# Multi-layer network of feed-forward, attention and recurrent mixers, float32

A Trainium2 kernel in raw Bass, and a series of changes to it. Each change is traced through the code, then its result is given.

The kernel builds one instruction list per engine through `Lane` objects. Each call returns a token of semaphore and count, and later calls pass such tokens as waits; the scalar, vector and Pool lanes also wait on their own previous operation. Weights arrive by DMA in the `NSLOT` = 6 slots of the ring, and, where its `split` is set, `stream` splits them into a rounded high part and a low remainder, so that each such product becomes three matmuls. Eight PSUM banks circulate through the deque `banks`, and `free` records the tokens that the next user of a bank must wait for. Activations move through `xT` in transposed form, through `arena` as scratch space, and through `h` and `hc` as residual streams.

## The inputs

The reference program's inputs, by name, type and shape:

~~~text
x: float32 [1, 256, 1024]
ffn1_norm: float32 [2, 1024]
ffn1_w_gate: float32 [2, 1024, 2816]
ffn1_w_up: float32 [2, 1024, 2816]
ffn1_w_down: float32 [2, 2816, 1024]
mix_norm: float32 [2, 1024]
w_in: float32 [2, 1024, 3792]
forget_bias: float32 [2, 8]
a_q_norm: float32 [2, 64]
a_k_norm: float32 [2, 64]
b_q_norm: float32 [2, 64]
b_k_norm: float32 [2, 64]
c_q_norm: float32 [2, 64]
c_k_norm: float32 [2, 64]
w_out: float32 [2, 1024, 1024]
ffn2_norm: float32 [2, 1024]
ffn2_w_gate: float32 [2, 1024, 2816]
ffn2_w_up: float32 [2, 1024, 2816]
ffn2_w_down: float32 [2, 2816, 1024]
c_2: float32 [1, 1024]
ctx_2: float32 [1, 256, 1024]
c_ctx_2: float32 [1024]
w_mod_2: float32 [2, 1024, 6144]
b_mod_2: float32 [2, 6144]
norm_g_2: float32 [2, 4, 1024]
ffn_w_up_2: float32 [2, 1024, 5632]
ffn_conv_w_2: float32 [2, 3, 3, 2816]
ffn_conv_b_2: float32 [2, 2816]
ffn_w_down_2: float32 [2, 2816, 1024]
ev_w_in_2: float32 [1, 1024, 3632]
ev_b_gates_2: float32 [1, 16]
ev_conv_w_2: float32 [1, 3, 1024]
ev_conv_b_2: float32 [1, 1024]
ev_gla_w2_2: float32 [1, 2, 16, 256]
ev_gla_b_2: float32 [1, 2, 256]
ev_head_g_2: float32 [1, 1024]
ev_w_out_2: float32 [1, 1024, 1024]
rw_mu_2: float32 [1, 6, 1024]
rw_w_rkv_2: float32 [1, 3, 1024, 1024]
rw_w_o_2: float32 [1, 1024, 1024]
rw_w0_2: float32 [1, 2, 1024]
rw_w1_2: float32 [1, 2, 1024, 64]
rw_w2_2: float32 [1, 2, 64, 1024]
rw_a0_2: float32 [1, 1024]
rw_a1_2: float32 [1, 1024, 64]
rw_a2_2: float32 [1, 64, 1024]
rw_g1_2: float32 [1, 1024, 128]
rw_g2_2: float32 [1, 128, 1024]
rw_kvec_2: float32 [1, 3, 1024]
rw_lnx_2: float32 [1, 2, 1024]
~~~

## The kernel

This version passes the check below. Parts that the changes do not touch are left out, as marked.

~~~python
from contextlib import ExitStack
from collections import deque
import numpy as np
import concourse.bass as bass
from concourse import mybir
F32 = mybir.dt.float32
F32R = mybir.dt.float32r
ALU = mybir.AluOpType
ACT = mybir.ActivationFunctionType
AX = mybir.AxisListType
STAGE = "all"
WS = 2048
NSLOT = 6
NH1 = 38
E05 = float(np.exp(np.float64(-0.5)))
class Lane:
    def __init__(self, sem, chained):
        self.sem, self.n, self.ops, self.chained = sem, 0, [], chained
    def __call__(self, fn, *after):
        waits = list(after)
        if self.chained and self.n:
            waits.append((self.sem, self.n))
        self.n += 1
        self.ops.append((waits, fn, self.sem, 1))
        return (self.sem, self.n)
    @property
    def last(self):
        return (self.sem, self.n)
# ... lines 29 to 48 left out
    def __init__(self, ap):
        self.ap, self.after = ap, []
def program(nc, dr, out):
    ctx = ExitStack()
    with ctx:
        def sb(name, shape):
            return ctx.enter_context(nc.sbuf_tensor(name, shape, F32))
        def sem(name):
            return ctx.enter_context(nc.semaphore(name))
        T = Lane(sem("pe_done"), False)
        A = Lane(sem("act_done"), True)
        D = Lane(sem("dve_done"), True)
        G = Lane(sem("pool_done"), True)
        S = Lane(None, False)
        psum = ctx.enter_context(nc.psum_tensor("psum", [128, 8, 512], F32))
        banks = deque(Bank(psum[:, i, :]) for i in range(8))
        def everyone():
            return [T.last, A.last, D.last] + ([G.last] if G.n else [])
        def free(b, *toks):
            b.after = list(toks)
            banks.append(b)
        te, ve, se, ge = nc.tensor, nc.vector, nc.scalar, nc.gpsimd
        def mms(specs, *after):
            def go():
                for o, l, r, a, z in specs:
                    last = te.matmul(o, l, r, start=a, stop=z)
                return last
            return T(go, *after)
        def trs(specs, *after):
            def go():
                for o, i in specs:
                    last = te.transpose(o, i, ident[0:i.shape[0], 0:i.shape[0]])
                return last
            return T(go, *after)
        def act(o, i, f, *after, bias=0.0, scale=1.0, acc=None):
            if acc is None:
                return A(lambda: se.activation(o, i, f, bias=bias, scale=scale), *after)
            return A(lambda: se.activation(o, i, f, bias=bias, scale=scale, accum_out=acc), *after)
        def acopy(o, i, *after, scale=1.0):
            return A(lambda: se.activation(o, i, ACT.Copy, scale=scale), *after)
        def tt(o, a, b, op, *after, on=None):
            if on is G:
                return G(lambda: ge.tensor_tensor(o, a, b, op), *after)
            return D(lambda: ve.tensor_tensor(o, a, b, op), *after)
        def tsc(o, a, s1, s2, op0, op1, *after):
            if op1 is None:
                return D(lambda: ve.tensor_scalar(o, a, s1, None, op0), *after)
            return D(lambda: ve.tensor_scalar(o, a, s1, s2, op0, op1), *after)
        def stt(o, a, s, b, op0, op1, *after):
            return D(lambda: ve.scalar_tensor_tensor(out=o, in0=a, scalar=s, in1=b, op0=op0, op1=op1), *after)
        def dcopy(o, i, *after):
            return D(lambda: ve.tensor_copy(o, i), *after)
        def red(o, i, op, *after):
            return D(lambda: ve.tensor_reduce(o, i, AX.X, op), *after)
        def rsq(o, i, *after):
            t = D(lambda: ve.reciprocal(o, i), *after)
            return act(o, o, ACT.Sqrt, t)
        def recip(o, i, *after):
            return D(lambda: ve.reciprocal(o, i), *after)
        def dset(o, v, *after):
            return D(lambda: ve.memset(o, v), *after)
        turn = [0]
        def evac(o, i, *after, scale=None, bias=None):
            turn[0] ^= 1
            if turn[0]:
                if scale is None:
                    return acopy(o, i, *after)
                return act(o, i, ACT.Identity, *after, scale=scale, bias=bias if bias is not None else 0.0)
            if scale is None:
                return dcopy(o, i, *after)
            if bias is None:
                return tsc(o, i, scale, None, ALU.mult, None, *after)
            return tsc(o, i, scale, bias, ALU.mult, ALU.add, *after)
        base = (nc.sbuf_base + 31) // 32 * 32
        RX = NSLOT * WS
# ... lines 124 to 127 left out
        def rounded(name, shape, at):
            return nc.alloc_sbuf_tensor_at(name, shape, F32R, offset=base + 4 * at)
        WL = rounded("ring_low", [128, NSLOT, WS], 0)
        XL = rounded("x_low", [128, 4096], RX)
        XH = rounded("x_high", [128, 4096], RX + AN)
        WH = [rounded(f"w_high{q}", [128, WS], RX + AN - WS * (q + 1)) for q in range(3)]
# ... lines 134 to 136 left out
        def wload(src):
            i, reader = slots.popleft()
            w = src.shape[-1]
            dst = ring[:, i, 0:w]
            slot_n[i] += 16
            S.ops.append(([reader], lambda: nc.sync.dma_start(dst, src), slot_sem[i], 16))
            return i, dst, (slot_sem[i], slot_n[i])
        def release(i, tok):
            slots.append((i, tok))
        load_n = [0]
        def load(dst, src, *after):
            s = sem(f"ld{load_n[0]}")
            load_n[0] += 1
            S.ops.append((list(after), lambda: nc.sync.dma_start(dst, src), s, 16))
            return (s, 16)
        def bc(ap, n):
            return ap.unsqueeze(2).to_broadcast([ap.shape[0], ap.shape[1], n])
        def bm(ap, n):
            return ap.unsqueeze(1).to_broadcast([ap.shape[0], n, ap.shape[1]])
        cst = sb("cst", [128, CN])
# ... lines 157 to 161 left out
        def cxb(name):
            o, w = COFF[name]
            return cx[:, o:o + w]
# ... lines 165 to 169 left out
        def P(name):
            o, w = POFF[name]
            return prm[:, o:o + w]
        ident = C("ident")
        h = sb("h", [128, 2, 1024])
        hc = sb("hc", [128, 2, 1024])
        t_x = load(h[:, :, :], dr["x"])
        t_ctx = load(hc[:, :, :], dr["ctx"])
        small = sb("small", [128, 256])
        eps = small[:, 255:256]
        for lane in (T, A, D, G):
            lane(lambda lane=lane: {id(T): te, id(A): se, id(D): ve, id(G): ge}[id(lane)].nop(), t_cst, t_prm, t_cx)
        junk_at = 0
        def norm_T(src, tiles, col0, scale, shift, ready, scratch):
            n = len(tiles)
            ss = small[:, 0:n]
            prev = [ready] if not isinstance(ready, list) else ready
            toks = []
            for j, t in enumerate(tiles):
                act(scratch[:, 0:1024], src[:, t, :], ACT.Square, prev, acc=small[:, j:j + 1])
            t0 = A.last
            tsc(small[:, 8:8 + n], ss, 1.0 / 1024, 1e-6, ALU.mult, ALU.add, t0, T.last)
            tr = rsq(small[:, 16:16 + n], small[:, 8:8 + n], D.last)
            for j, t in enumerate(tiles):
                toks.append(tsc(scratch[:, 1024 * (j + 1):1024 * (j + 2)], src[:, t, :], small[:, 16 + j:17 + j],
                                None, ALU.mult, None, tr))
            for k in range(8):
                b = banks.popleft()
                t = trs([(b.ap[:, 128 * j:128 * j + 128], scratch[:, 1024 * (j + 1) + 128 * k:1024 * (j + 1) + 128 * k + 128])
                         for j in range(n)], b.after, toks)
                e = evac(xT[:, k, col0:col0 + 128 * n], b.ap[:, 0:128 * n], t, scale=scale(k),
                         bias=None if shift is None else shift(k))
                free(b, e)
            return [A.last, D.last]
        def stream(srcs, split, fence, NB=3):
            items = []
            hfree = [fence] * NB
            def get(j):
                ahead = NB if split else 1
                while len(items) < min(j + ahead, len(srcs)):
                    n = len(items)
                    i, wt, tw = wload(srcs[n])
                    w = wt.shape[-1]
                    if not split:
                        items.append((i, [wt], tw))
                        continue
                    hi, lo = WH[n % NB][:, 0:w], WL[:, i, 0:w]
                    t = acopy(hi, wt, tw, hfree[n % NB])
                    t = tt(lo, wt, hi.bitcast(F32), ALU.subtract, t)
                    items.append((i, [hi, lo], t))
                return items[j][1], items[j][2]
            def done(j, tok):
                hfree[j % NB] = tok
                release(items[j][0], tok)
            return get, done
        def products(o, l, r, a, z):
            if len(l) == 1:
                return [(o, l[0], r[0], a, z)]
            return [(o, l[0], r[0], a, False), (o, l[0], r[1], False, False), (o, l[1], r[0], False, z)]
        def split_x(x, cols, fence):
            h3, l3 = [y[:, :].rearrange("p (k t) -> p k t", k=8) for y in (XH, XL)]
            for k in range(8):
                t = acopy(h3[:, k, 0:cols], x[:, k, 0:cols], fence)
                t = tt(l3[:, k, 0:cols], x[:, k, 0:cols], h3[:, k, 0:cols].bitcast(F32), ALU.subtract, t)
            return (lambda k, c: [h3[:, k, c], l3[:, k, c]]), t
        def proj_tok(lhs, KC, src, widths, tbs, ready, take, fence=None, NB=3, group=None):
            G4 = (KC + 3) // 4
            split = len(lhs(0, tbs[0])) == 2
            get, done = stream([src(n, g) for n in range(len(widths)) for g in range(G4)], split, fence, NB)
            m = 0
            gt = {0: group(0, 0, None) if group else None}
            used = {}
            for n, w in enumerate(widths):
                bs = [banks.popleft() for _ in tbs]
                for g in range(G4):
                    kc = min(4, KC - 4 * g)
                    wt, tw = get(m)
                    if group and m + 1 < G4 * len(widths):
                        gt[m + 1] = group(m + 1, (m + 1) % G4, used.get(m - 1))
                    for j, tb in enumerate(tbs):
                        sp = []
                        for k in range(kc):
                            sp += products(bs[j].ap[:, 0:w], lhs(4 * g + k, tb) if not group else lhs((m, k), tb),
                                           [y[:, k * w:(k + 1) * w] for y in wt], g == 0 and k == 0,
                                           4 * g + k == KC - 1)
                        t = mms(sp, tw, ready, gt.get(m), bs[j].after if g == 0 else None)
                        if g == G4 - 1:
                            free(bs[j], take(n, tb, bs[j].ap[:, 0:w], t))
                    done(m, t)
                    used[m] = t
                    m += 1
        def ffn(tok, w_gu, w_dn, ready, gate, take, fence):
            hT = arena[:, 0:22 * tok].rearrange("p (k t) -> p k t", k=22)
            xs, tx = split_x(xT, tok, ready)
            get, done = stream(w_gu, True, fence)
            c = slice(0, tok)
            late = None
            for f in range(22):
                wt, tw = get(f)
                bg, bu = banks.popleft(), banks.popleft()
                def half(b, o_, *after):
                    sp = []
                    for k in range(8):
                        sp += products(b.ap[:, 0:tok], [y[:, o_ + 128 * k:o_ + 128 * k + 128] for y in wt], xs(k, c),
                                       k == 0, k == 7)
                    return mms(sp, b.after, *after)
                tg = half(bg, 0, tw, tx)
                tu = half(bu, 1024)
                done(f, tu)
                tg2, rest = gate(f, bg.ap, bu.ap, hT, tg, tu)
                free(bg, tg2)
                if late:
                    free(late[1], late[0]())
                late = (rest, bu)
            free(late[1], late[0]())
            hh, hl = [y[:, 0:8 * tok].rearrange("p (q k t) -> p q k t", q=2, k=4) for y in (XH, XL)]
            start = T.last
            def group(m, g, after):
                kc = min(4, 22 - 4 * g)
                src_ = hT[:, 4 * g:4 * g + kc, :]
                t = acopy(hh[:, m % 2, 0:kc, :], src_, start, after, D.last)
                return tt(hl[:, m % 2, 0:kc, :], src_, hh[:, m % 2, 0:kc, :].bitcast(F32), ALU.subtract, t)
            def lhs(mk, tb):
                m, k = mk if isinstance(mk, tuple) else (0, 0)
                return [y[:, m % 2, k, 128 * tb:128 * tb + 128] for y in (hh, hl)]
            proj_tok(lhs, 22, lambda n, g: w_dn[n, g][:, 0:512 * min(4, 22 - 4 * g)],
                     [512, 512], list(range(tok // 128)), None, take, None, 3, group)
        def ffn1_layer(l, w):
            gcol = P("ng")[:, (w * 2 + l) * 8:(w * 2 + l) * 8 + 8]
            scr = arena[:, 0:3 * 1024]
            sil = arena[:, 22 * 256:22 * 256 + 1024].rearrange("p (a t) -> p a t", a=4)
            fence = everyone()
            ready = norm_T(h, [0, 1], 0, lambda k: gcol[:, k:k + 1], None, [t_x] + fence, scr)
            used = {}
            def gate(f, bg, bu, hT, tg, tu):
                s = sil[:, f % 4, :]
                ta = act(s, bg[:, 0:256], ACT.Silu, tg, used.get(f % 4), ready if f < 2 else None)
                def rest():
                    used[f % 4] = tt(hT[:, f, :], s, bu[:, 0:256], ALU.mult, ta, tu)
                    return used[f % 4]
                return ta, rest
            def take(n, tb, p, t):
                return stt(h[:, tb, 512 * n:512 * n + 512], p, 0.5, h[:, tb, 512 * n:512 * n + 512],
                           ALU.mult, ALU.add, t)
            nm = ("f1", "f2")[w - 0] if w < 2 else None
            ffn(256, [dr[nm + "_gu"][l, f] for f in range(22)], dr[nm + "_dn"][l], ready, gate, take, fence)
        def mixer1(l):
            o = [0]
            def ar(n):
                o[0] += n
                return arena[:, o[0] - n:o[0]]
            X = ar(5120)
            scr = X[:, 0:3072]
            ready = norm_T(h, [0, 1], 0, lambda k: P("ng")[:, (4 + l) * 8 + k:(4 + l) * 8 + k + 1], None,
                           everyone(), scr)
            PP = ar(2 * 3792).rearrange("p (b n) -> p b n", b=2)
            gn = ar(29 * 64)
            t_gn = load(gn, dr["hg"][l], everyone())
            widths = [512] * 7 + [208]
            def take(n, tb, p, t):
                w = widths[n]
                return evac(PP[:, tb, 512 * n:512 * n + w], p, t)
# ... lines 332 to 336 left out
            Y = ar(29 * 64 + 4 * 704)
# ... lines 338 to 371 left out
            HT = X.rearrange("p (a t) -> p a t", a=20)
# ... lines 373 to 395 left out
            RL = Y[:, 0:2048].rearrange("p (h t) -> p h t", h=8)
            wk = ar(256)
            for tb in range(2):
                N = 128 * (tb + 1)
                gate = D.last
                for j in range(4):
                    b = banks.popleft()
# ... lines 403 to 406 left out
                    free(b, act(RL[:, 2 * j0 + r:2 * j0 + r + 3:2, 0:N], b.ap.rearrange("p (a t) -> p a t", a=2)[:, :, 0:N],
                                ACT.Relu, t, gate))
                for j in range(8):
                    stt(wk[:, 0:N], RL[:, j, 0:N], wi[:, tb, j:j + 1], wk[:, 0:N] if j else cm[:, tb, 0:N],
                        ALU.mult, ALU.add, A.last)
                m8 = small[:, 200:208]
                for _ in range(8):
                    D(lambda N=N: ve.max(m8, wk[:, 0:N]))
                    D(lambda N=N: ve.match_replace(wk[:, 0:N], m8, wk[:, 0:N], -3e38))
                tsc(am[:, tb, 0:N], wk[:, 0:N], -2e38, -1e30, ALU.is_ge, ALU.mult)
                tt(am[:, tb, 0:N], am[:, tb, 0:N], cm[:, tb, 0:N], ALU.add)
            heads = ([("a", i, 4 + i // 2, i % 2, 19, V0) for i in range(4)]
                     + [("b", 4 + i, 6 + i // 2, i % 2, 8 + i // 2, BV0 + 64 * i) for i in range(4)]
                     + [("c", 8 + i, 10 + i // 2, i % 2, 14 + i // 2, CV0 + 64 * i) for i in range(8)])
            OO = Y[:, 2048:4096].rearrange("p (b n) -> p b n", b=2)
            NB = 4
            SS = ar(NB * 512).rearrange("p (i a t) -> p i a t", i=NB, a=2)
            PT = ar(NB * 512).rearrange("p (i t) -> p i t", i=NB)
# ... lines 425 to 429 left out
            obanks = {}
            def finish_pair(tb, pr, i, N, te_):
                b = banks.popleft()
                nk = tb + 1
                t = trs([(b.ap[:, 128 * (a * nk + kb):128 * (a * nk + kb) + 128], SS[:, i, a, 128 * kb:128 * kb + 128])
                         for a in range(2) for kb in range(nk)], b.after, te_)
                ss_free[i] = t
                e = evac(PT[:, i, 0:256 * nk], b.ap[:, 0:256 * nk], t, pt_free.get(i))
                free(b, e)
                if (tb, pr // 4) not in obanks:
                    obanks[tb, pr // 4] = banks.popleft()
                ob = obanks[tb, pr // 4]
                specs = []
                for a in range(2):
                    hd = 4 * (pr // 2) + pr % 2 + 2 * a
                    v0 = heads[hd][5]
                    specs += [(ob.ap[:, 64 * (hd % 8):64 * (hd % 8) + 64],
                               PT[:, i, 128 * (a * nk + kb):128 * (a * nk + kb) + 128],
                               PP[:, kb, v0:v0 + 64], kb == 0, kb == nk - 1) for kb in range(nk)]
                pt_free[i] = t = mms(specs, e, ob.after if pr % 4 == 0 else None)
                if pr % 4 == 3:
                    q = pr // 4
                    sl = sums[:, tb, 8 * q:8 * q + 8]
                    recip(sl, sl, te_)
                    dst = OO[:, tb, 512 * q:512 * q + 512]
                    e = tt(dst.rearrange("p (h d) -> p h d", d=64), ob.ap.rearrange("p (h d) -> p h d", d=64),
                           bc(sl, 64), ALU.mult, t)
                    free(ob, e)
                    if q == 1:
                        tt(dst, dst, PP[:, tb, CG0:CG0 + 512], ALU.mult, t_cg)
            for tb in range(2):
                N = 128 * (tb + 1)
                for pr in range(8):
# ... lines 463 to 478 left out
                    if kind == "c":
                        for a in range(2):
                            e = stt(dst[:, a, :], b3[:, a, :], c8[:, 8 * tb + hh[a] - 8:8 * tb + hh[a] - 7],
                                    cm[:, tb, 0:N], ALU.subtract, ALU.add, t, ss_free.get(i))
                    else:
                        e = tt(dst, b3, bm((am if kind == "a" else cm)[:, tb, 0:N], 2), ALU.add, t, ss_free.get(i))
                    free(b, e)
                    red(st[:, i, 0:2], dst, ALU.max)
                    t = tsc(st[:, i, 2:4], st[:, i, 0:2], -0.125, None, ALU.mult, None, A.last)
                    for a in range(2):
                        t2 = act(dst[:, a, :], dst[:, a, :], ACT.Exp, t, scale=0.125, bias=st[:, i, 2 + a:3 + a],
                                 acc=sums[:, tb, hh[a]:hh[a] + 1])
                    pend.append((tb, pr, i, N, t2))
                    if len(pend) > 2:
                        finish_pair(*pend.popleft())
            while pend:
                finish_pair(*pend.popleft())
            t_o = D.last
            for k in range(8):
                b = banks.popleft()
                t = trs([(b.ap[:, 128 * tb:128 * tb + 128], OO[:, tb, 128 * k:128 * k + 128]) for tb in range(2)],
                        b.after, t_o)
                free(b, evac(xT[:, k, 0:256], b.ap[:, 0:256], t))
            def take2(n, tb, p, t):
                d = h[:, tb, 512 * n:512 * n + 512]
                return tt(d, p, d, ALU.add, t)
            fence = everyone()
            xs, tx = split_x(xT, 256, fence)
            proj_tok(lambda k, tb: xs(k, slice(128 * tb, 128 * tb + 128)), 8,
                     lambda n, g: dr["w_out"][l, n, g], [512, 512], [0, 1], tx, take2, fence)
        modT = sb("modT", [128, 96])
        modD = sb("modD", [128, 64])
        mT = modT[:, :].rearrange("p (c k w) -> p c k w", c=6, k=8)
        mD = modD[:, :].rearrange("p (c k w) -> p c k w", c=4, k=8)
        ng2 = P("ng2").rearrange("p (l i k) -> p l i k", l=2, i=4)
        def proj_feat(rhs, cols_, src, nout, ready, take, fence=None, NB=2):
            get, done = stream([src(j) for j in range((nout + 1) // 2)], len(rhs(0)) == 2, fence, NB)
            for j in range((nout + 1) // 2):
                wt, tw = get(j)
                for a in range(min(2, nout - 2 * j)):
                    b = banks.popleft()
                    sp = []
                    for k in range(8):
                        sp += products(b.ap[:, 0:cols_], [y[:, 256 * k + 128 * a:256 * k + 128 * a + 128] for y in wt],
                                       rhs(k), k == 0, k == 7)
                    t = mms(sp, tw, ready, b.after)
                    free(b, take(2 * j + a, b.ap[:, 0:cols_], t))
                done(j, t)
        def modulation(l):
            start = everyone()
            sc = arena[:, 0:16]
            rows = arena[:, 16:16 + 1024].rearrange("p (i n) -> p i n", i=2)
            ts = act(sc, P("cc"), ACT.Silu, start)
            s3 = sc.rearrange("p (w k) -> p w k", w=2)
            bt = banks.popleft()
            bt_after = bt.after
            rfree = {}
            for n in range(12):
                b = banks.popleft()
                for g in range(2):
                    i, wt, tw = wload(dr["w_mod"][l, n, g])
                    t = mms([(b.ap[0:2, :], s3[:, :, 4 * g + k], wt[:, 512 * k:512 * k + 512], g == 0 and k == 0,
                              g == 1 and k == 3) for k in range(4)], tw, ts, b.after if g == 0 else None)
                    release(i, t)
                e = evac(rows[0:2, n % 2, :], b.ap[0:2, :], t, rfree.get(n % 2))
                free(b, e)
                rfree[n % 2] = t = trs([(bt.ap[:, 8 * n + 2 * q:8 * n + 2 * q + 2], rows[0:2, n % 2, 128 * q:128 * q + 128])
                                        for q in range(4)], e, bt_after)
            m3 = modT[:, :].rearrange("p (k w) -> p k w", w=2)
            free(bt, tt(m3, bt.ap[:, 0:96].rearrange("p (k w) -> p k w", w=2), bc(P("bm")[:, 48 * l:48 * l + 48], 2),
                        ALU.add, t))
            for i in (0, 1):
                stt(mD[:, 2 * i, :, :], mT[:, 3 * i + 1, :, :], 1.0, bc(ng2[:, l, 2 * i, :], 2), ALU.add, ALU.mult)
                tt(mD[:, 2 * i + 1, :, :], mT[:, 3 * i + 2, :, :], bc(ng2[:, l, 2 * i + 1, :], 2), ALU.mult)
            return D.last
        def mod_norm(part, both, ready, scratch):
            out = []
            if both:
                out += norm_T(hc, [0, 1], 0, lambda k: mD[:, 2 * part, k, 1:2], lambda k: mT[:, 3 * part, k, 1:2],
                              ready + [t_ctx], scratch)
            out += norm_T(h, [0, 1], 256 if both else 0, lambda k: mD[:, 2 * part, k, 0:1],
                          lambda k: mT[:, 3 * part, k, 0:1], everyone(), scratch)
            return out
        def gate_add(dst, Y, y0, part, w, ready, scratch):
# ... lines 563 to 577 left out
        def conv_ffn(l, both):
# ... lines 579 to 584 left out
            G_ = arena[:, o:o + nb * 396].rearrange("p (i r c) -> p i r c", i=nb, r=6)
# ... lines 586 to 588 left out
            AC = arena[:, o:o + 3 * 512].rearrange("p (i t) -> p i t", i=3)
# ... lines 590 to 595 left out
            def gate(f, bg, bu, hT, tg, tu):
                i, q = f % nb, f % 3
                g = G_[:, i, :, :]
                t1 = acopy(g[:, 1:5, 1:65], bg[:, lat0:lat0 + 256].rearrange("p (r c) -> p r c", r=4), tg, z, cu.get(i))
                a = AC[:, q, :]
                if both:
                    t1 = acopy(Gc[:, i, 1:257], bg[:, 0:256], tg)
                al = a[:, lat0:lat0 + 256].rearrange("p (r c) -> p r c", r=4)
                t2 = tsc(al, g[:, 0:4, 0:64], w9[:, l, 0, f:f + 1], fb[:, l, f:f + 1], ALU.mult, ALU.add, t1, au.get(q))
                for j in range(1, 9):
                    r, c = j // 3, j % 3
                    stt(al, g[:, r:r + 4, c:c + 64], w9[:, l, j, f:f + 1], al, ALU.mult, ALU.add)
                if both:
                    ac = a[:, 0:256]
                    tsc(ac, Gc[:, i, 0:256], w9[:, l, 3, f:f + 1], fb[:, l, f:f + 1], ALU.mult, ALU.add)
                    for j in (1, 2):
                        stt(ac, Gc[:, i, j:j + 256], w9[:, l, 3 + j, f:f + 1], ac, ALU.mult, ALU.add)
                cu[i] = t_c = D.last
                def rest():
                    t3 = act(a[:, 0:tok], a[:, 0:tok], ACT.Gelu_apprx_tanh, t_c)
                    au[q] = tt(hT[:, f, :], a[:, 0:tok], bu[:, 0:tok], ALU.mult, t3, tu)
                    return au[q]
                return t1, rest
            Y = arena[:, 22 * tok:22 * tok + 2 * tok * 4].rearrange("p (b n) -> p b n", n=1024)
            def take(n, tb, p, t):
                return evac(Y[:, tb, 512 * n:512 * n + 512], p, t, D.last if n == 0 else None, A.last if n == 0 else None)
            ffn(tok, [dr["fu"][l, f] for f in range(22)], dr["fd"][l], ready, gate, take, fence)
            scr2 = arena[:, 0:1024]
            r = everyone()
            if both:
                gate_add(hc, Y, 0, 1, 1, r, scr2)
# ... lines 627 to 629 left out
        def ev_mixer():
            t_cx = load(cx[:, 0:768], dr["cxc"], everyone())
            o = [0]
            def ar(n):
                o[0] += n
                return arena[:, o[0] - n:o[0]]
            QK = ar(4096)
            MV = ar(4 * 4 * 129).rearrange("p (b h v) -> p b h v", b=4, h=4)
            MOG = ar(4096).rearrange("p (b n) -> p b n", b=4)
            Y8 = ar(4096).rearrange("p (b n) -> p b n", b=4)
            GQ = ar(2048).rearrange("p (c t) -> p c t", c=4)
            GV = ar(2048).rearrange("p (b n) -> p b n", b=4)
            GLR = ar(512)
            MG = ar(64).rearrange("p (b n) -> p b n", b=4)
# ... lines 644 to 682 left out
            ORD = ({0: 0, 1: 1, 2: 2, 3: 3}, {1: 0, 0: 1, 3: 2, 2: 3})
            DIAG = (C("U"), C("L"))
# ... lines 685 to 689 left out
            RB, RG, RM = [[ar(512) for _ in range(2)] for _ in range(3)]
# ... lines 691 to 725 left out
            PT = [ar(2048).rearrange("p (k t) -> p k t", k=4) for _ in range(2)]
            EE = ar(1024).rearrange("p (i t) -> p i t", i=2)
# ... lines 728 to 732 left out
            for hd in range(4):
# ... lines 734 to 739 left out
                for kb in range(4):
                    bq = banks.popleft()
                    c0 = 0 if kb < 2 else 256
                    t = mms([(bq.ap[:, c0:512], q8[:, 4 + hd, 128 * kb:128 * kb + 128], q8[:, hd, c0:512], True, True)],
                            bq.after, ready)
                    for z in range(2):
                        tbs = [tb for tb in range(4) if ORD[z][tb] >= ORD[z][kb]]
                        lo, hi = (128 * min(tbs), 128 * max(tbs) + 128)
                        E = EE[:, ne % 2, lo:hi]
                        col = 16 * z + 4 * kb + hd
                        t1 = tsc(E, bm_[z][0].ap[:, lo:hi], gc[:, col:col + 1], 0.0, ALU.add, ALU.min, bm_[z][1],
                                 A.last)
                        t2 = act(E, E, ACT.Exp, t1)
                        p = PT[z][:, kb, lo:hi]
                        stt(p, bq.ap[:, lo:hi], 128 ** -0.5, E, ALU.mult, ALU.mult, t, t2, pt_free[z])
                        pd = PT[z][:, kb, 128 * kb:128 * kb + 128]
                        tt(pd, pd, DIAG[z], ALU.mult)
                        ne += 1
                    free(bq, D.last)
                for b, _ in bm_:
                    free(b, D.last)
                td = D.last
                for z in range(2):
                    for tp in range(2):
                        b = banks.popleft()
                        specs = []
                        for a in range(2):
                            tb = 2 * tp + a
                            ks = [kb for kb in range(4) if ORD[z][kb] <= ORD[z][tb]]
                            specs += [(b.ap[:, 256 * a:256 * a + 129], PT[z][:, kb, 128 * tb:128 * tb + 128],
                                       MV[:, kb, hd, :], n == 0, n == len(ks) - 1) for n, kb in enumerate(ks)]
                        t = mms(specs, b.after, td, ones_t)
                        for a in range(2):
                            tb = 2 * tp + a
# ... lines 774 to 789 left out
            LA = ar(2048).rearrange("p (b n) -> p b n", b=4)
# ... lines 791 to 800 left out
            B, DX, EX, QT, KT, QB, KB, TM = [ar(512) for _ in range(8)]
            AT = [ar(512) for _ in range(2)]
            KBT = ar(512)
            SS = ar(128)
            gm = C("gm").rearrange("p (z m j) -> p z m j", z=2, m=5)
            def t4(x, m):
                return x.rearrange("p (a b m) -> p a b m", b=2, m=m)
            for z in range(2):
                for hp in range(2):
# ... lines 810 to 814 left out
                    for lev, m in enumerate((8, 8, 16, 32, 64)):
# ... lines 816 to 835 left out
                        for a in range(2):
# ... lines 837 to 840 left out
                            b3 = b.ap.rearrange("p (c j) -> p c j", c=4)
                            mk = bm(gm[:, z, lev, :], 4)
                            dst = AT[a] if lev == 0 else TM
                            e = tt(dst.rearrange("p (c j) -> p c j", c=4), b3, mk, ALU.mult, tm)
                            free(b, e)
                            if lev:
                                tt(AT[a], AT[a], TM, ALU.add)
                    act(EX, B, ACT.Exp, D.last, scale=1.0 / 16)
                    tt(QB, q, EX, ALU.mult, A.last)
                    last = 127 if z == 0 else 0
                    b3, d3 = [x.rearrange("p (c j) -> p c j", c=4) for x in (B, DX)]
                    tt(d3, b3[:, :, last:last + 1].to_broadcast([128, 4, 128]), b3, ALU.subtract)
                    bl = small[:, 64:68]
                    dcopy(bl, EX.rearrange("p (c j) -> p c j", c=4)[:, :, last])
                    act(EX, DX, ACT.Exp, D.last, scale=1.0 / 16)
                    t = tt(KB, k, EX, ALU.mult, A.last, T.last)
                    b = banks.popleft()
                    t = trs([(b.ap[:, 128 * c:128 * c + 128], KB[:, 128 * c:128 * c + 128]) for c in range(4)],
                            b.after, t)
                    free(b, dcopy(KBT, b.ap, t))
                    ob = [banks.popleft() for _ in range(2)]
                    order = [0, 1, 2, 3] if z == 0 else [1, 0, 3, 2]
                    for n, c in enumerate(order):
# ... lines 864 to 871 left out
                        if n < 3:
# ... lines 873 to 877 left out
                            else:
                                free(b, stt(SS, SS, bl[:, c:c + 1], b.ap[:, 0:128], ALU.mult, ALU.add, t, to))
                    for a in range(2):
                        y = Y8[:, :, 512 + v0 + 128 * a:512 + v0 + 128 * a + 128]
                        x = ob[a].ap.rearrange("p (c j) -> p c j", c=4)
                        if z == 0:
                            e = dcopy(y, x, to)
                        else:
                            e = tt(y, x, y, ALU.add, to)
                        free(ob[a], e)
            o[0] = tmp0
            SQ = ar(1024)
            for tb in range(4):
                act(SQ, Y8[:, tb, :], ACT.Square, D.last)
                red(small[:, 8 * tb:8 * tb + 8], SQ.rearrange("p (h d) -> p h d", h=8), ALU.add, A.last)
            tsc(small[:, 32:64], small[:, 0:32], 1.0 / 128, 1e-6, ALU.mult, ALU.add)
            t = rsq(small[:, 96:128], small[:, 32:64])
            y3 = Y8.rearrange("p b (h d) -> p (b h) d", d=128)
            tt(y3, y3, bc(small[:, 96:128], 128), ALU.mult, t)
            t = tt(Y8, Y8, MOG, ALU.mult)
            for k in range(8):
                b = banks.popleft()
                t2 = trs([(b.ap[:, 128 * tb:128 * tb + 128], Y8[:, tb, 128 * k:128 * k + 128]) for tb in range(4)],
                         b.after, t)
                free(b, evac(xT[:, k, :], b.ap, t2, scale=P("hg2")[:, k:k + 1]))
            YO = QK.rearrange("p (b n) -> p b n", b=4)
            fence = everyone()
            xs, tx = split_x(xT, 512, fence)
            proj_tok(lambda k, tb: xs(k, slice(128 * tb, 128 * tb + 128)), 8,
# ... lines 907 to 911 left out
        def rwkv():
            t_cx = load(cx[:, :], dr["cxb"], everyone())
            o = [0]
            def ar(n):
                o[0] += n
                return arena[:, o[0] - n:o[0]]
            XX = ar(4096).rearrange("p (k t) -> p k t", k=8)
            XM = [ar(4096).rearrange("p (k t) -> p k t", k=8) for _ in range(2)]
            K = ar(4096).rearrange("p (k t) -> p k t", k=8)
            KK = ar(4096).rearrange("p (k t) -> p k t", k=8)
            AK = ar(4096).rearrange("p (k t) -> p k t", k=8)
            TH = ar(512)
            GS = ar(256)
            TA = ar(512)
            rest = o[0]
            R = hc[:, :, :].rearrange("p b (k t) -> p (b k) t", t=256)
# ... lines 928 to 930 left out
            def shift(q, a, b_, n):
                d, s = XX[:, 2 * q:2 * q + 2, a:b_], x2[:, 2 * q:2 * q + 2, a - n:b_ - n]
                tt(d, d, s, ALU.add)
# ... lines 934 to 949 left out
            def mix(i, lo=0):
# ... lines 951 to 955 left out
                return m, t
            def used():
                xfree[(turn_[0] - 1) % 2] = T.last
            def low_rank(x, src, rows, lo, t):
                i, wt, tw = wload(src)
                b = banks.popleft()
# ... lines 962 to 1012 left out
            VT = XX
# ... lines 1014 to 1019 left out
            BV = X0[:, 0:2048].rearrange("p (k t) -> p k t", k=8)
            YZ = X0[:, 2048:4096].rearrange("p (c k v) -> p c k v", c=4, k=8)
            VZ = X1.rearrange("p (c k v) -> p c k v", c=8, k=8)
# ... lines 1023 to 1048 left out
            def unit(n):
                return tmp(4 * n).rearrange("p (k t) -> p k t", k=4)
# ... lines 1051 to 1053 left out
            ST = tmp(512).rearrange("p (k v) -> p k v", k=8)
            PC = small[:, 96:112]
# ... lines 1056 to 1060 left out
            LW = XX.rearrange("p k t -> p (k t)").rearrange("p (b n) -> p b n", b=4)
# ... lines 1062 to 1077 left out
            def twice(x):
                return x.unsqueeze(1).to_broadcast([128, 2, 64])
            def wide(b, a):
                return b.ap[:, 128 * a:128 * a + 128].rearrange("p (i v) -> p i v", i=2)
            def scan(z, g, t_lw):
# ... lines 1083 to 1088 left out
                for n, c in enumerate(order):
# ... lines 1090 to 1153 left out
                    MT, RA, RB, AT, BT = lt, tf, uu, mj, e13
                    V = lambda a: VZ[:, c, 4 * g + a, :]
                    S_ = lambda a: ST[:, 4 * g + a, :]
# ... lines 1157 to 1235 left out
            SQ = XX.rearrange("p k t -> p (k t)")[:, 0:2048]
# ... lines 1237 to 1264 left out
            YO = K.rearrange("p k t -> p (k t)")[:, 0:2048].rearrange("p (b n) -> p b n", b=2)
# ... lines 1266 to 1310 left out
        def _(eng):
            T.run(eng)
        @block.scalar
        def _(eng):
            A.run(eng)
        @block.vector
        def _(eng):
            D.run(eng)
        @block.gpsimd
        def _(eng):
            G.run(eng)
        @block.sync
        def _(eng):
            S.run(eng)
            eng.wait_ge(s_out, 16)
def constants():
    i = np.arange(128)[:, None]
    j = np.arange(128)[None, :]
    out = {}
    out["ident"] = (i == j)
    t = np.arange(256)
    inv = 1.0 / (10000.0 ** (np.arange(0, 64, 2, dtype=np.float32) / np.float32(64)))
    ang = (t.astype(np.float32)[:, None] * inv.astype(np.float32)[None, :]).astype(np.float32)
    for name, f in (("cos", np.cos), ("sin", np.sin)):
        out[name] = f(ang.astype(np.float64)).reshape(2, 128, 32).transpose(1, 0, 2).reshape(128, 64)
    s = np.arange(256).reshape(2, 128).T
    out["tri8"] = np.where(s[:, :, None] <= t[None, None, :], -8.0, 0.0).reshape(128, 512)
    out["cmask"] = np.where(t[None, None, :] <= s[:, :, None], 0.0, -1e30).reshape(128, 512)
    more_constants(out)
    return {k: np.ascontiguousarray(np.asarray(v, np.float32)) for k, v in out.items()}
# ... lines 1341 to 1346 left out
def cols(a):
    return a.reshape(-1, 8, 128).transpose(2, 0, 1).reshape(128, -1)
def params(x):
    out = {}
    out["ng"] = cols(np.concatenate([x["ffn1_norm"], x["ffn2_norm"], x["mix_norm"]]))
    out["fb"] = np.tile(x["forget_bias"].reshape(1, 16), (128, 1))
    more_params(out, x)
    return out
def tile_nk(w, widths, order=None):
    K, N = w.shape
    KC = K // 128
    G4 = (KC + 3) // 4
    out = np.zeros((len(widths), G4, 128, 2048), w.dtype)
    at = 0
    for n, wd in enumerate(widths):
        for g in range(G4):
            kc = min(4, KC - 4 * g)
            b = w[512 * g:512 * g + 128 * kc, at:at + wd].reshape(kc, 128, wd).transpose(1, 0, 2)
            out[n, g, :, 0:kc * wd] = b.reshape(128, kc * wd)
        at += wd
    return out
def tile_col(w, cb=128):
    K, N = w.shape
    return w.reshape(K // 128, 128, N // cb, cb).transpose(2, 1, 0, 3).reshape(N // cb, 128, K // 128 * cb)
# ... lines 1371 to 1378 left out
def layout(x):
# ... lines 1380 to 1394 left out
    a["hg"] = np.stack([np.tile(np.concatenate(
        [np.tile(x[n][l], r) for n, r in (("a_q_norm", 4), ("a_k_norm", 1), ("b_q_norm", 4), ("b_k_norm", 4),
# ... lines 1397 to 1399 left out
def kernel(**inputs):
# ... lines 1401 to 1404 left out
    POFF, PN = offsets(p)
    nc = _bacc.Bacc("TRN2", target_bir_lowering=False, num_devices=1)
    arrays, dr = {}, {}
    for name, v in a.items():
        arrays["in_" + name] = v
        dr[name] = nc.dram_tensor("in_" + name, v.shape, mybir.dt.from_np(v.dtype), kind="ExternalInput").ap()
    out = nc.dram_tensor("out_0", (128, 2, 1024), F32, kind="ExternalOutput").ap()
# ... lines 1412 to 1415 left out
AN = 27336
# ... lines 1417 to 1434 left out
def colsF(a):
    return a.reshape(-1, 22, 128).transpose(2, 0, 1).reshape(128, -1)
def more_params(out, x):
# ... lines 1438 to 1442 left out
    out["bg"] = np.tile(x["ev_b_gates_2"], (128, 1))
# ... lines 1444 to 1450 left out
def more_layout(a, x):
    def lowr(w):
        return w.reshape(8, 128, -1).transpose(1, 0, 2).reshape(128, -1)
# ... lines 1454 to 1456 left out
    a["cxc"] = np.concatenate([np.tile(x["ev_gla_b_2"].reshape(1, 512), (128, 1)), w2p], 1)
# ... lines 1458 to 1481 left out
    f[:, 0:1536] = np.concatenate([s[k] for k in ("mq", "mk", "gq", "gk")], 1)
    f[:, 1536:1552] = s["glr"][:, 0:16]
    f[:, 1568:1584] = s["glr"][:, 16:32]
    a["evf"] = tile_col(f, 256)
    a["evt"] = tile_nk(np.concatenate([s[k] for k in ("mv", "mo", "gv", "gg", "mg")], 1), [512] * 4 + [16])
    a["evo"] = tile_nk(x["ev_w_out_2"][0], [512] * 2)
LEAD = 1
CONST = constants()
CA = {k: CONST.pop(k) for k in ("cos", "sin", "tri8", "cmask")}
CB = {k: CONST.pop(k) for k in ("tri2", "jm", "ms", "mi", "bones")}
COFF, CN = offsets(CONST)
COFFA, CXA = offsets(CA)
COFFB, CXB = offsets(CB)
COFF.update(COFFA)
COFF.update(COFFB)
CXN = max(CXA, CXB)
~~~

## The check

Each version is built for the chip and then run in the instruction-level simulator with its race detector on. The run must end, and the outputs must be finite and agree with the reference within bounds. A version can fail by a data race (a PSUM bank conflict among them), a semaphore race, a deadlock, NaN or inf, wrong values, a read of memory that it has not written, or a refusal by the build. The simulator fills memory that was never written with NaN and refuses most reads of bytes that still belong to an earlier tile.

## Change 1, to the kernel above

This one passes the check and is taken as given; a later change starts from it.

~~~diff
--- before.py
+++ after.py
@@ -1485,7 +1485,7 @@
     a["evf"] = tile_col(f, 256)
     a["evt"] = tile_nk(np.concatenate([s[k] for k in ("mv", "mo", "gv", "gg", "mg")], 1), [512] * 4 + [16])
     a["evo"] = tile_nk(x["ev_w_out_2"][0], [512] * 2)
-LEAD = 1
+LEAD = 2
 CONST = constants()
 CA = {k: CONST.pop(k) for k in ("cos", "sin", "tri8", "cmask")}
 CB = {k: CONST.pop(k) for k in ("tri2", "jm", "ms", "mi", "bones")}
~~~

## Change 2, to the kernel above

~~~diff
--- before.py
+++ after.py
@@ -179,7 +179,9 @@
         eps = small[:, 255:256]
         for lane in (T, A, D, G):
             lane(lambda lane=lane: {id(T): te, id(A): se, id(D): ve, id(G): ge}[id(lane)].nop(), t_cst, t_prm, t_cx)
-        junk_at = 0
+        modT = [sb(f"modT{l}", [128, 96]) for l in range(2)]
+        t_silu = act(P("cc"), P("cc"), ACT.Silu)
+        s3 = P("cc").rearrange("p (w k) -> p w k", w=2)
         def norm_T(src, tiles, col0, scale, shift, ready, scratch):
             n = len(tiles)
             ss = small[:, 0:n]
@@ -413,6 +415,7 @@
                 for _ in range(8):
                     D(lambda N=N: ve.max(m8, wk[:, 0:N]))
                     D(lambda N=N: ve.match_replace(wk[:, 0:N], m8, wk[:, 0:N], -3e38))
+                fill(0, 3)
                 tsc(am[:, tb, 0:N], wk[:, 0:N], -2e38, -1e30, ALU.is_ge, ALU.mult)
                 tt(am[:, tb, 0:N], am[:, tb, 0:N], cm[:, tb, 0:N], ALU.add)
             heads = ([("a", i, 4 + i // 2, i % 2, 19, V0) for i in range(4)]
@@ -491,6 +494,8 @@
                     pend.append((tb, pr, i, N, t2))
                     if len(pend) > 2:
                         finish_pair(*pend.popleft())
+                    if pr % 2:
+                        fill(0)
             while pend:
                 finish_pair(*pend.popleft())
             t_o = D.last
@@ -506,9 +511,8 @@
             xs, tx = split_x(xT, 256, fence)
             proj_tok(lambda k, tb: xs(k, slice(128 * tb, 128 * tb + 128)), 8,
                      lambda n, g: dr["w_out"][l, n, g], [512, 512], [0, 1], tx, take2, fence)
-        modT = sb("modT", [128, 96])
         modD = sb("modD", [128, 64])
-        mT = modT[:, :].rearrange("p (c k w) -> p c k w", c=6, k=8)
+        mT = None
         mD = modD[:, :].rearrange("p (c k w) -> p c k w", c=4, k=8)
         ng2 = P("ng2").rearrange("p (l i k) -> p l i k", l=2, i=4)
         def proj_feat(rhs, cols_, src, nout, ready, take, fence=None, NB=2):
@@ -524,31 +528,45 @@
                     t = mms(sp, tw, ready, b.after)
                     free(b, take(2 * j + a, b.ap[:, 0:cols_], t))
                 done(j, t)
-        def modulation(l):
-            start = everyone()
-            sc = arena[:, 0:16]
-            rows = arena[:, 16:16 + 1024].rearrange("p (i n) -> p i n", i=2)
-            ts = act(sc, P("cc"), ACT.Silu, start)
-            s3 = sc.rearrange("p (w k) -> p w k", w=2)
-            bt = banks.popleft()
-            bt_after = bt.after
-            rfree = {}
+        def mod_steps(l):
+            out = modT[l][:, :].rearrange("p (k w) -> p k w", w=2)
+            rows = xT[0:2, 0:2, 256:512]
+            r4 = xT[0:2, 0:2, 256:512]
+            bias = P("bm")[:, 48 * l:48 * l + 48]
+            late = None
+            def turn_over(n, e):
+                bt = banks.popleft()
+                t = trs([(bt.ap[:, 2 * q:2 * q + 2], r4[:, q // 2, 128 * (q % 2):128 * (q % 2) + 128])
+                         for q in range(4)], e, bt.after)
+                free(bt, tt(out[:, 4 * n:4 * n + 4, :], bt.ap[:, 0:8].rearrange("p (k w) -> p k w", w=2),
+                            bc(bias[:, 4 * n:4 * n + 4], 2), ALU.add, t))
             for n in range(12):
                 b = banks.popleft()
                 for g in range(2):
                     i, wt, tw = wload(dr["w_mod"][l, n, g])
                     t = mms([(b.ap[0:2, :], s3[:, :, 4 * g + k], wt[:, 512 * k:512 * k + 512], g == 0 and k == 0,
-                              g == 1 and k == 3) for k in range(4)], tw, ts, b.after if g == 0 else None)
+                              g == 1 and k == 3) for k in range(4)], tw, t_silu, b.after if g == 0 else None)
                     release(i, t)
-                e = evac(rows[0:2, n % 2, :], b.ap[0:2, :], t, rfree.get(n % 2))
-                free(b, e)
-                rfree[n % 2] = t = trs([(bt.ap[:, 8 * n + 2 * q:8 * n + 2 * q + 2], rows[0:2, n % 2, 128 * q:128 * q + 128])
-                                        for q in range(4)], e, bt_after)
-            m3 = modT[:, :].rearrange("p (k w) -> p k w", w=2)
-            free(bt, tt(m3, bt.ap[:, 0:96].rearrange("p (k w) -> p k w", w=2), bc(P("bm")[:, 48 * l:48 * l + 48], 2),
-                        ALU.add, t))
+                    if g == 0 and late:
+                        turn_over(*late)
+                    if g == 1:
+                        e = acopy(rows, b.ap[0:2, :].rearrange("p (a n) -> p a n", a=2), t)
+                        free(b, e)
+                        late = (n, e)
+                    yield
+            turn_over(*late)
+        mod = [mod_steps(l) for l in range(2)]
+        def fill(l, n=1):
+            for _ in range(n):
+                next(mod[l], None)
+        def modulation(l):
+            nonlocal mT
+            fill(l, 25)
+            mT = modT[l][:, :].rearrange("p (c k w) -> p c k w", c=6, k=8)
+            start = everyone()
             for i in (0, 1):
-                stt(mD[:, 2 * i, :, :], mT[:, 3 * i + 1, :, :], 1.0, bc(ng2[:, l, 2 * i, :], 2), ALU.add, ALU.mult)
+                stt(mD[:, 2 * i, :, :], mT[:, 3 * i + 1, :, :], 1.0, bc(ng2[:, l, 2 * i, :], 2), ALU.add, ALU.mult,
+                    start)
                 tt(mD[:, 2 * i + 1, :, :], mT[:, 3 * i + 2, :, :], bc(ng2[:, l, 2 * i + 1, :], 2), ALU.mult)
             return D.last
         def mod_norm(part, both, ready, scratch):
@@ -756,6 +774,8 @@
                         tt(pd, pd, DIAG[z], ALU.mult)
                         ne += 1
                     free(bq, D.last)
+                    if kb % 2:
+                        fill(1)
                 for b, _ in bm_:
                     free(b, D.last)
                 td = D.last
@@ -845,6 +865,8 @@
                             free(b, e)
                             if lev:
                                 tt(AT[a], AT[a], TM, ALU.add)
+                        if lev:
+                            fill(1)
                     act(EX, B, ACT.Exp, D.last, scale=1.0 / 16)
                     tt(QB, q, EX, ALU.mult, A.last)
                     last = 127 if z == 0 else 0
~~~

The modulation products become a generator, advanced by `fill` inside `mixer1` and `ev_mixer`, with each row block staged in columns 256 to 511 of `xT` and transposed one step later. Two things are to be checked: whether every staged block is transposed before anything else writes those columns of `xT`, and whether a bank held across a `yield` always leaves `banks` enough entries for the surrounding code.

`rows` is a single buffer, `xT[0:2, 0:2, 256:512]`. A step with `g == 1` stages block n there by `acopy`, and only the following `next` calls `turn_over`. `mixer1` makes 2 · 3 + 8 = 14 steps per call, so the first call returns with block 6 still staged and exposed; its own evacuation stops at column 256.

In `ev_mixer`, `fill(1)` runs 4 · 2 = 8 times over `kb` and 2 · 2 · 4 = 16 times over `lev`: 24 steps for 24 yields. The last stages block 11 of `mod[1]`, whose transposes need a 25th `next`, made by `fill(l, 25)` in `modulation`. Before that, `evac(xT[:, k, :], b.ap, t2, ...)` rewrites all 512 columns for k = 0 and 1. The transposes then read whatever later writers left there instead of block 11, and entries 44 to 47 of `modT[1]`, the second gate for features 512 to 1023, are wrong.

A step holds `b` over one yield, and `turn_over` returns `bt` at once. Beside the two banks of `bm_` that makes four of eight, so the banks suffice; the gate values do not.

Verdict: it gives wrong values.

Result: the version gave wrong values.

~~~text
output 0 (1, 256, 1024): relative error 2.830e-01 (under 2e-2 is asked for); farthest at (0, 144, 578): 0.28782570362091064 for 10.849827766418457
~~~

## Change 3, on top of change 1

~~~diff
--- before.py
+++ after.py
@@ -263,7 +263,6 @@
             xs, tx = split_x(xT, tok, ready)
             get, done = stream(w_gu, True, fence)
             c = slice(0, tok)
-            late = None
             for f in range(22):
                 wt, tw = get(f)
                 bg, bu = banks.popleft(), banks.popleft()
@@ -276,12 +275,9 @@
                 tg = half(bg, 0, tw, tx)
                 tu = half(bu, 1024)
                 done(f, tu)
-                tg2, rest = gate(f, bg.ap, bu.ap, hT, tg, tu)
+                tg2, td = gate(f, bg.ap, bu.ap, hT, tg, tu)
                 free(bg, tg2)
-                if late:
-                    free(late[1], late[0]())
-                late = (rest, bu)
-            free(late[1], late[0]())
+                free(bu, td)
             hh, hl = [y[:, 0:8 * tok].rearrange("p (q k t) -> p q k t", q=2, k=4) for y in (XH, XL)]
             start = T.last
             def group(m, g, after):
@@ -304,10 +300,9 @@
             def gate(f, bg, bu, hT, tg, tu):
                 s = sil[:, f % 4, :]
                 ta = act(s, bg[:, 0:256], ACT.Silu, tg, used.get(f % 4), ready if f < 2 else None)
-                def rest():
-                    used[f % 4] = tt(hT[:, f, :], s, bu[:, 0:256], ALU.mult, ta, tu)
-                    return used[f % 4]
-                return ta, rest
+                td = tt(hT[:, f, :], s, bu[:, 0:256], ALU.mult, ta, tu)
+                used[f % 4] = td
+                return ta, td
             def take(n, tb, p, t):
                 return stt(h[:, tb, 512 * n:512 * n + 512], p, 0.5, h[:, tb, 512 * n:512 * n + 512],
                            ALU.mult, ALU.add, t)
@@ -610,12 +605,11 @@
                     tsc(ac, Gc[:, i, 0:256], w9[:, l, 3, f:f + 1], fb[:, l, f:f + 1], ALU.mult, ALU.add)
                     for j in (1, 2):
                         stt(ac, Gc[:, i, j:j + 256], w9[:, l, 3 + j, f:f + 1], ac, ALU.mult, ALU.add)
-                cu[i] = t_c = D.last
-                def rest():
-                    t3 = act(a[:, 0:tok], a[:, 0:tok], ACT.Gelu_apprx_tanh, t_c)
-                    au[q] = tt(hT[:, f, :], a[:, 0:tok], bu[:, 0:tok], ALU.mult, t3, tu)
-                    return au[q]
-                return t1, rest
+                cu[i] = D.last
+                t3 = act(a[:, 0:tok], a[:, 0:tok], ACT.Gelu_apprx_tanh, D.last)
+                td = tt(hT[:, f, :], a[:, 0:tok], bu[:, 0:tok], ALU.mult, t3, tu)
+                au[q] = td
+                return t1, td
             Y = arena[:, 22 * tok:22 * tok + 2 * tok * 4].rearrange("p (b n) -> p b n", n=1024)
             def take(n, tb, p, t):
                 return evac(Y[:, tb, 512 * n:512 * n + 512], p, t, D.last if n == 0 else None, A.last if n == 0 else None)
~~~

The deferred `rest` closures and the `late` variable are removed, so each `gate` issues its closing activation and product at once and `ffn` frees `bg` and `bu` in the same iteration. Two things are to be checked: whether `td` completes only after the last read of `bu`, and whether the tokens in `used`, `cu` and `au` still guard every reuse of `sil`, `G_` and `AC`.

In both versions of `gate` the only reader of `bu` is the product `td = tt(hT[:, f, :], ..., ALU.mult, ...)`, and its token is what `free(bu, td)` stores. The next matmul group in that bank waits on `b.after`, so it starts after the read. `bg` goes back on `ta`, its one reader, or on `t1`, the last `acopy`; lane `A` is chained, so an earlier `acopy` has finished too. Two banks are popped and two returned per iteration.

`sil` has four slots: `act` waits on `used.get(f % 4)`, the `td` of step f-4, which is the only reader of `s`. `cu[i] = D.last` is taken after the last `stt`, so it covers every read of `G_` and `Gc`, and the first `acopy` waits on it. `AC` has three slots: the opening `tsc` waits on `au.get(q)`, the `td` of step f-3, which itself waited on the Gelu `t3`. After the loop, `group` waits on `D.last`, which includes the final `td`, so `hT` is complete. Each new wait names an operation already appended, so no circle forms.

Verdict: it passes the check.

Result: the version passed the check.

## Change 4, to the kernel above

~~~diff
--- before.py
+++ after.py
@@ -179,7 +179,9 @@
         eps = small[:, 255:256]
         for lane in (T, A, D, G):
             lane(lambda lane=lane: {id(T): te, id(A): se, id(D): ve, id(G): ge}[id(lane)].nop(), t_cst, t_prm, t_cx)
-        junk_at = 0
+        modT = [sb(f"modT{l}", [128, 96]) for l in range(2)]
+        t_silu = act(P("cc"), P("cc"), ACT.Silu)
+        s3 = P("cc").rearrange("p (w k) -> p w k", w=2)
         def norm_T(src, tiles, col0, scale, shift, ready, scratch):
             n = len(tiles)
             ss = small[:, 0:n]
@@ -413,6 +415,7 @@
                 for _ in range(8):
                     D(lambda N=N: ve.max(m8, wk[:, 0:N]))
                     D(lambda N=N: ve.match_replace(wk[:, 0:N], m8, wk[:, 0:N], -3e38))
+                fill(0, 3)
                 tsc(am[:, tb, 0:N], wk[:, 0:N], -2e38, -1e30, ALU.is_ge, ALU.mult)
                 tt(am[:, tb, 0:N], am[:, tb, 0:N], cm[:, tb, 0:N], ALU.add)
             heads = ([("a", i, 4 + i // 2, i % 2, 19, V0) for i in range(4)]
@@ -491,8 +494,11 @@
                     pend.append((tb, pr, i, N, t2))
                     if len(pend) > 2:
                         finish_pair(*pend.popleft())
+                    if pr % 2:
+                        fill(0)
             while pend:
                 finish_pair(*pend.popleft())
+            flush()
             t_o = D.last
             for k in range(8):
                 b = banks.popleft()
@@ -506,9 +512,8 @@
             xs, tx = split_x(xT, 256, fence)
             proj_tok(lambda k, tb: xs(k, slice(128 * tb, 128 * tb + 128)), 8,
                      lambda n, g: dr["w_out"][l, n, g], [512, 512], [0, 1], tx, take2, fence)
-        modT = sb("modT", [128, 96])
         modD = sb("modD", [128, 64])
-        mT = modT[:, :].rearrange("p (c k w) -> p c k w", c=6, k=8)
+        mT = None
         mD = modD[:, :].rearrange("p (c k w) -> p c k w", c=4, k=8)
         ng2 = P("ng2").rearrange("p (l i k) -> p l i k", l=2, i=4)
         def proj_feat(rhs, cols_, src, nout, ready, take, fence=None, NB=2):
@@ -524,31 +529,48 @@
                     t = mms(sp, tw, ready, b.after)
                     free(b, take(2 * j + a, b.ap[:, 0:cols_], t))
                 done(j, t)
-        def modulation(l):
-            start = everyone()
-            sc = arena[:, 0:16]
-            rows = arena[:, 16:16 + 1024].rearrange("p (i n) -> p i n", i=2)
-            ts = act(sc, P("cc"), ACT.Silu, start)
-            s3 = sc.rearrange("p (w k) -> p w k", w=2)
-            bt = banks.popleft()
-            bt_after = bt.after
-            rfree = {}
+        def mod_steps(l):
+            out = modT[l][:, :].rearrange("p (k w) -> p k w", w=2)
+            rows = xT[0:2, 0:2, 256:512]
+            r4 = xT[0:2, 0:2, 256:512]
+            bias = P("bm")[:, 48 * l:48 * l + 48]
+            def turn_over(n, e):
+                bt = banks.popleft()
+                t = trs([(bt.ap[:, 2 * q:2 * q + 2], r4[:, q // 2, 128 * (q % 2):128 * (q % 2) + 128])
+                         for q in range(4)], e, bt.after)
+                free(bt, tt(out[:, 4 * n:4 * n + 4, :], bt.ap[:, 0:8].rearrange("p (k w) -> p k w", w=2),
+                            bc(bias[:, 4 * n:4 * n + 4], 2), ALU.add, t))
             for n in range(12):
                 b = banks.popleft()
                 for g in range(2):
                     i, wt, tw = wload(dr["w_mod"][l, n, g])
                     t = mms([(b.ap[0:2, :], s3[:, :, 4 * g + k], wt[:, 512 * k:512 * k + 512], g == 0 and k == 0,
-                              g == 1 and k == 3) for k in range(4)], tw, ts, b.after if g == 0 else None)
+                              g == 1 and k == 3) for k in range(4)], tw, t_silu, b.after if g == 0 else None)
                     release(i, t)
-                e = evac(rows[0:2, n % 2, :], b.ap[0:2, :], t, rfree.get(n % 2))
-                free(b, e)
-                rfree[n % 2] = t = trs([(bt.ap[:, 8 * n + 2 * q:8 * n + 2 * q + 2], rows[0:2, n % 2, 128 * q:128 * q + 128])
-                                        for q in range(4)], e, bt_after)
-            m3 = modT[:, :].rearrange("p (k w) -> p k w", w=2)
-            free(bt, tt(m3, bt.ap[:, 0:96].rearrange("p (k w) -> p k w", w=2), bc(P("bm")[:, 48 * l:48 * l + 48], 2),
-                        ALU.add, t))
+                    flush()
+                    if g == 1:
+                        e = acopy(rows, b.ap[0:2, :].rearrange("p (a n) -> p a n", a=2), t)
+                        free(b, e)
+                        late.append((turn_over, n, e))
+                    yield
+        late = []
+        def flush():
+            while late:
+                f, n, e = late.pop()
+                f(n, e)
+        mod = [mod_steps(l) for l in range(2)]
+        def fill(l, n=1):
+            for _ in range(n):
+                next(mod[l], None)
+        def modulation(l):
+            nonlocal mT
+            fill(l, 25)
+            flush()
+            mT = modT[l][:, :].rearrange("p (c k w) -> p c k w", c=6, k=8)
+            start = everyone()
             for i in (0, 1):
-                stt(mD[:, 2 * i, :, :], mT[:, 3 * i + 1, :, :], 1.0, bc(ng2[:, l, 2 * i, :], 2), ALU.add, ALU.mult)
+                stt(mD[:, 2 * i, :, :], mT[:, 3 * i + 1, :, :], 1.0, bc(ng2[:, l, 2 * i, :], 2), ALU.add, ALU.mult,
+                    start)
                 tt(mD[:, 2 * i + 1, :, :], mT[:, 3 * i + 2, :, :], bc(ng2[:, l, 2 * i + 1, :], 2), ALU.mult)
             return D.last
         def mod_norm(part, both, ready, scratch):
@@ -756,6 +778,8 @@
                         tt(pd, pd, DIAG[z], ALU.mult)
                         ne += 1
                     free(bq, D.last)
+                    if kb % 2:
+                        fill(1)
                 for b, _ in bm_:
                     free(b, D.last)
                 td = D.last
@@ -845,6 +869,8 @@
                             free(b, e)
                             if lev:
                                 tt(AT[a], AT[a], TM, ALU.add)
+                        if lev:
+                            fill(1)
                     act(EX, B, ACT.Exp, D.last, scale=1.0 / 16)
                     tt(QB, q, EX, ALU.mult, A.last)
                     last = 127 if z == 0 else 0
~~~

The modulation products become a generator advanced by `fill` in `mixer1` and `ev_mixer`, staging rows in `xT`; `flush` drains pending transposes inside each step, after the attention pairs of `mixer1`, and in `modulation`. Two things are to be checked: whether the block left in `late` by each mixer's final step is transposed before `xT` columns 256 to 511 are rewritten, and whether `s3` is read only after `t_silu`.

Every block is staged in the same place, `rows = xT[0:2, 0:2, 256:512]`, and its transposes are issued by the next `flush()`. `mixer1` ends its attention pairs with such a call, so nothing stays in `late` there.

`ev_mixer` calls `fill(1)` on odd `kb`, 2 for each of 4 heads, and on `lev` 1 to 4 for each of 4 (`z`, `hp`) pairs: 8 + 16 = 24 steps. Step 24 is n = 11, `g == 1`; its `flush()` precedes its own `acopy`, so block 11 is left in `late`. `ev_mixer` then runs `evac(xT[:, k, :], b.ap, t2, ...)`, which for k = 0 and 1 covers columns 256 to 511. D's `red` waits on `A.last`, so these writes follow the `acopy` in order. The `flush()` in `modulation` therefore transposes whatever later writers left there, not block 11, into entries 44 to 47 of `modT[1]`: chunk 5, the second gate, features 512 to 1023.

`s3` views `P("cc")`. Silu runs there once on the chained lane `A`, behind the `nop` that waits on `t_prm`, and every product waits on `t_silu`. That place holds, but the gate is wrong.

Verdict: it gives wrong values.

Result: the version gave wrong values.

~~~text
output 0 (1, 256, 1024): relative error 2.777e-01 (under 2e-2 is asked for); farthest at (0, 144, 578): 0.3177466094493866 for 10.849827766418457
~~~
